# A change to a kernel

A Trainium2 kernel in raw Bass. Each change is traced through the code before it is run; then its result is given, and at the end why.

## The inputs

From the reference program:

~~~python
D_MODEL = 1024
BATCH = 1
SEQ = 256
DEPTH = 1
HEAD_DIM = 64
MIX_WIDTH = D_MODEL
ATTN_HEADS = 6
ATTN_KV_HEADS = 2
ATTN_GROUP = ATTN_HEADS // ATTN_KV_HEADS
ATTN_WIDTH = ATTN_HEADS * HEAD_DIM
ATTN_KV_WIDTH = ATTN_KV_HEADS * HEAD_DIM
WINDOW = 128
BLOCK_Q = 128
N_BUCKETS = 32
MAX_EXACT = N_BUCKETS // 2
MAX_DISTANCE = WINDOW
RWKV_HEADS = 6
RWKV_HEAD_DIM = 64
RWKV_WIDTH = RWKV_HEADS * RWKV_HEAD_DIM
D_DECAY_LORA = 32
D_AAA_LORA = 32
D_MV_LORA = 16
D_GATE_LORA = 64
RWKV_SHIFT_COLS = 3 * RWKV_WIDTH + D_DECAY_LORA + D_AAA_LORA + D_GATE_LORA
MEM_TOKENS = 256
MEM_HEADS = 4
MEM_WIDTH = MIX_WIDTH - ATTN_WIDTH - RWKV_WIDTH
IN_BASE = ATTN_WIDTH + 2 * ATTN_KV_WIDTH + RWKV_SHIFT_COLS + MEM_WIDTH
D_FF = 2816
CONV_WIDTH = 3
EPS = 1e-6
GN_EPS = 64e-5
L2_EPS = 1e-12
MOBA_HEADS = 8
MOBA_HEAD_DIM = 64
MOBA_BLOCK = 256
MOBA_TOPK = 3
MOBA_Q_CHUNK = 64
DIFF_HEADS = 4
DIFF_HEAD_DIM = 64
ATTN_Q_BLOCK = 128
ROPE_THETA = 10000.0
N_GROUPS = 4
EXPERT_TOPK = 2
def setup_inputs(seed=0):
    out = dict(first_inputs(seed))
    for name, value in second_inputs(seed + 1).items():
        if name != "x":
            out[name + "_2"] = value
    return out
def setup_inputs(seed=0):
    import zlib
    import numpy as np
    out = dict(_drawn_inputs(seed))
    spreads = {}
    factors = {'attn_q_norm': 3.748,
     'attn_k_norm': 3.945,
     'attn_sinks': 8.0,
     'rwkv_w2': 2.744,
     'rwkv_k_k': 3.917,
     'rwkv_ln_b': 7.286,
     'mem_norm_g': 5.857,
     'mem_q_norm': 8.0,
     'mem_k_norm': 8.0,
     'conv_b': 3.394,
     'b_ada_2': 3.362,
     'norm1_g_2': 8.0,
     'lambda_q1_2': 8.0,
     'lambda_k1_2': 8.0,
     'lambda_q2_2': 3.106,
     'lambda_k2_2': 7.409,
     'diff_subln_g_2': 8.0,
     'norm2_g_2': 7.447,
     'b_group_2': 8.0,
     'b_expert_2': 22.271,
     'final_g_2': 8.266}
    for name, (base, spread) in spreads.items():
        noise = np.random.default_rng([zlib.crc32(name.encode()), seed]).standard_normal(out[name].shape)
        drawn = base * np.exp(spread * noise) if base else spread * noise
        out[name] = jnp.asarray(drawn.astype(out[name].dtype))
    for name, factor in factors.items():
        out[name] = (out[name] * factor).astype(out[name].dtype)
    return out
~~~

## The kernel

This version passes the check below. Parts that the changes do not touch are left out, as marked.

~~~python
import math
import numpy as np
import concourse.bass as bass
from concourse import mybir
T = 256
D = 1024
NEG = -1.0e30
LAM0 = 0.8 - 0.6 * math.exp(-0.3 * 0)
NSLOT = 32
NE = 32
def const_layout():
    names = [("ident", 128), ("ones", 128), ("perm", 128), ("cos", 256), ("sin", 256),
# ... lines 13 to 15 left out
    at, off = {}, 0
    for n, w in names:
        at[n] = (off, w)
# ... lines 19 to 21 left out
    at, width = const_layout()
# ... lines 23 to 71 left out
PARAMS = [("mix_norm_g", 8), ("mem_norm_g", 8), ("ffn_norm_g", 8), ("norm1_g_2", 8), ("norm2_g_2", 8), ("c_2", 8),
# ... lines 73 to 75 left out
          ("", 44), ("b_ada_2", 48), ("conv_b", 44), ("conv_w", 132)]
END = object()
SEMS = ["par", "par2", "x", "mem", "cst", "cst2", "bias", "gb", "rt", "fg", "out", "done", "go0", "go1", "go2",
        *[f"ring{i}" for i in range(7)],
        "zero", "pc", "par_v", "nsc", "nve", "npe", "nhi", "nlo", "ht1", "ft2", "fs_v", "fs_a",
        "rp", "rp_sb", "shift", "qp", "qk_sb", "bias_mm", "bias_v", "band", "lam", "lam_e",
        "hs_mm", "hs_v", "hs_r", "qk_sq", "qn_mm", "qn", "kb", "cp", "ada_mm", "ada_sb", "ada_sum", "ada", "md",
        *[f"u{i}_{n}" for i in range(3) for n in ("sc", "v", "e", "tr", "pt", "o", "c", "l")],
        "r_z", "r_mm", "r_lt", "r_lo", "r_kk", "r_kp", "r_L", "r_E", "r_AR", "r_bs", "r_T",
        "r_m", "r_x", "r_t", "r_u", "r_rhs", "r_sa",
        "r_y", "r_st", "r_c", "r_n", "wo_mm", "x1",
# ... lines 87 to 93 stand in the diff
        self.n = 0
    def up(self):
        self.n += 1
# ... lines 97 to 99 left out
        self.eng, self.seen = eng, {}
    def wait_ge(self, sem, value):
        if self.seen.get(id(sem), 0) < value:
            self.eng.wait_ge(sem, value)
            self.seen[id(sem)] = value
def block_kernel(nc, A, out):
# ... lines 106 to 112 left out
    MUL, ADD, SUB, MAX, EQ = ALU.mult, ALU.add, ALU.subtract, ALU.max, ALU.is_equal
# ... lines 114 to 117 left out
    with ctx:
# ... lines 119 to 123 left out
        def v(ap, n):
            return ap.rearrange("p (n t) -> p n t", n=n)
        def bc(ap, shape):
            return ap.to_broadcast(shape)
        psum = [ctx.enter_context(nc.psum_tensor(f"ps{i}", [128, 512], F))[:, :] for i in range(8)]
# ... lines 129 to 134 left out
        modc = sb("modc", 27552, 32)
        mods = sb("mods", 27584, 32)
# ... lines 137 to 178 left out
        sg = sb("sg", RB + 7176, 768)
# ... lines 180 to 200 left out
        ht2 = sb("ht2", 49312, 2048)
        junk2 = sb("junk2", 51360, 1024)
        Q = [sb(f"q{i}", 36000 + 1024 * i, 1024) for i in range(6)]
        rt = sb("rt", 42144, 512)
# ... lines 205 to 217 left out
        X2 = sb("x2", 41632, 2048)
# ... lines 219 to 227 left out
        hh = [sb(f"hh{i}", 51376 + 256 * i, 256) for i in range(2)]
        hts = [sb(f"hts{i}", 51888 + 128 * i, 128) for i in range(2)]
        ost = [sb(f"ost{i}", 44008 + 1024 * i, 1024) for i in range(2)]
        C = {n: cst[:, o:o + w] for n, (o, w) in CL.items() if o < CA}
        C.update({n: cst2[:, o - CA:o - CA + w] for n, (o, w) in CL.items() if o >= CA})
        ident, ones = C["ident"], C["ones"]
        def sml(o, n):
            return small[:, o:o + n]
        nss, nrr = sml(0, 12), sml(12, 12)
        lam = sml(24, 6)
        st1 = [sml(30, 12), sml(42, 12)]
# ... lines 239 to 244 stand in the diff
            n_par += cnt
        n_first = gpos[""]
        def col(name, i=0, n=1):
            return par[:, gpos[name] + i:gpos[name] + i + n]
        plist, plist2 = [], []
        for name, cnt in PARAMS:
# ... lines 251 to 253 left out
            if name in ("attn_q_norm", "attn_k_norm", "mem_q_norm", "mem_k_norm"):
                for h in range(2):
                    plist.append((rows[r0 % 128:r0 % 128 + 1, 128 * (r0 // 128) + 64 * h:128 * (r0 // 128) + 64 * h + 64], A[name]))
                continue
            flat = A[name]
            if name == "conv_w":
                flat = flat.rearrange("a i (t p) -> (a i t) p", p=128)
            elif name == "rwkv_r_k":
# ... lines 262 to 265 left out
            while i < cnt:
                r = r0 + i
                m = min(cnt - i, 128 - r % 128)
                (plist2 if r >= 128 else plist).append((rows[r % 128:r % 128 + m, 128 * (r // 128):128 * (r // 128) + 128], flat[i:i + m, :]))
                i += m
        plist2.append((L2[0:32, :], A["rwkv_w2"][0, :, :]))
        plist2.append((L2[32:64, :], A["rwkv_a2"][0, :, :]))
        plist2.append((L2[64:128, :], A["rwkv_g2"][0, :, :]))
        plist2.append((relb[64:96, 0:6], A["rel_bias"]))
# ... lines 275 to 280 stand in the diff
            return (lambda sl: sl[:, at:at + k * n].rearrange("p (k n) -> p k n", k=k)), ap[:, c0:c0 + n].rearrange("(k p) n -> p k n", p=128)
        w_in, w_kv, w_ada = A["w_in"][0, :, :], A["w_mem_kv"][0, :, :], A["w_ada_2"][0, :, :]
        w_o, w_up, w_dn = A["w_out"][0, :, :], A["w_up"][0, :, :], A["w_down"][0, :, :]
        w_in2, w_o2 = A["w_in_2"][0, :, :], A["w_out_2"][0, :, :]
# ... lines 285 to 294 left out
        at = 0
        for name, part in [(("in", 0), wcols(w_in, 640, 512)), (("in", 1), wcols(w_in, 1152, 512)), (("in", 2), wcols(w_in, 1664, 512)),
                           (("in", 3), wcols(w_in, 0, 512)), (("in", 4), wcols(w_in, 512, 128)), (("kv", 0), wcols(w_kv, 0, 512)),
                           *[(("ada", i), wcols(w_ada, 512 * i, 512)) for i in range(12)],
                           *[(("out", i), wcols(w_o, 512 * i, 512)) for i in range(2)]]:
            place(name, at % 3, part)
            at += 1
        late = [*[(("up", i), (wcols(w_up, 256 * i, 256), wcols(w_up, 2816 + 256 * i, 256, 2048))) for i in range(11)],
                *[(("down", i), (wcols(w_dn[512 * i:min(512 * i + 512, 2816), :], 0, 1024),)) for i in range(6)],
                *[(("in2", i), (wcols(w_in2, 512 * i, 512),)) for i in range(10)],
                (("pm", 0), (wcols(A["w_proj_moba_2"][0, :, :], 0, 1024),)), (("pd", 0), (wcols(A["w_proj_diff_2"][0, :, :], 0, 1024),)),
                *[(("out2", i), (wcols(w_o2, 512 * i, 512),)) for i in range(2)]]
# ... lines 307 to 313 stand in the diff
        halves = [(("up", c), chunks["up", c].ap[:, 2048 * z:2048 * z + 2048].rearrange("p (k n) -> p k n", k=8)) for c in range(11) for z in range(2)]
        for c in range(6):
            k = 4 if c < 5 else 2
# ... lines 317 to 325 left out
        def used(name):
# ... lines 327 to 332 left out
            if name[0] == "ada":
# ... lines 334 to 336 left out
            return (s["m_dn"], name[1] + 1) if name[2] == 2 else (s["m_gu"], name[1] + 1)
# ... lines 338 to 343 left out
        def mm(q, o, l, r, start=True, stop=True):
            return q.eng.matmul(o, l, r, start=start, stop=stop, skip_group_check=True)
# ... lines 346 to 349 left out
        def par_pe(q, i, n, b):
            take(q, b)
            q.eng.transpose(psum[b][:, 0:n], rows[0:n, 128 * i:128 * i + 128], ident[0:n, 0:n]).then_inc(s["pc"], 1)
# ... lines 353 to 356 left out
        def norm_sc(q, n, src, rdy, junk):
            e = q.eng
            for h in range(2):
# ... lines 360 to 362 left out
                e.activation(junk, src[:, h, :], ACT.Square, accum_out=nss[:, 2 * n + h:2 * n + h + 1]).then_inc(s["nsc"], 1)
                q.wait_ge(s["nve"], 6 * n + 3 * h + 2)
                e.activation(nss[:, 2 * n + h:2 * n + h + 1], nrr[:, 2 * n + h:2 * n + h + 1], ACT.Sqrt).then_inc(s["nsc"], 1)
        def norm_ve(q, n, src, dst, after=()):
# ... lines 367 to 369 left out
            for h in range(2):
                a, b = nss[:, 2 * n + h:2 * n + h + 1], nrr[:, 2 * n + h:2 * n + h + 1]
                q.wait_ge(s["nsc"], 4 * n + 2 * h + 1)
                e.tensor_scalar(b, a, 1.0 / 1024, 1e-6, MUL, ADD).then_inc(s["nve"], 1)
                q.wait_ge(s["nve"], 6 * n + 3 * h + 1)
# ... lines 375 to 388 stand in the diff
            e = q.eng
            for h in range(2):
                for k in range(0, 8, 4):
# ... lines 392 to 399 left out
        def hi_sc(q, n, src, parts, sem, per):
            for h in range(2):
                for k in range(0, 8, 4):
                    i = 2 * h + k // 4
                    sl = (slice(None), slice(k, k + 4), slice(128 * h, 128 * h + 128))
                    q.wait_ge(s[sem], per * (i + 1))
                    q.eng.activation(v(parts[0], 8)[sl], v(src, 8)[sl], ACT.Copy).then_inc(s["nhi"], 1)
# ... lines 407 to 422 left out
        def rproj_sc(q):
            for i in range(5):
                q.wait_ge(s["rp"], i + 1)
                q.eng.activation(v(pz, 10)[:, 2 * i:2 * i + 2, 1:257], v(psum[i], 2), ACT.Copy).then_inc(s["rp_sb"], 1)
        shv, pzv = v(sh, 10), v(pz, 10)
        def shift_ve(q):
# ... lines 429 to 434 left out
            e.tensor_tensor(shv, shv, bc(col("rwkv_mu", 0, 10).unsqueeze(2), [128, 10, 256]), MUL).then_inc(s["shift"], 1)
# ... lines 436 to 466 left out
        def qkproj_sc(q):
            for i in range(4):
                q.wait_ge(s["qp"], i + 1)
                q.eng.activation(qkv[:, 2 * i:2 * i + 2, :], v(psum[i], 2), ACT.Copy).then_inc(s["qk_sb"], 1)
            q.wait_ge(s["qp"], 5)
            q.eng.activation(va, psum[4][:, 0:256], ACT.Copy).then_inc(s["qk_sb"], 1)
            q.wait_ge(s["qp"], 6)
            q.eng.activation(vm, psum[5], ACT.Copy).then_inc(s["qk_sb"], 1)
# ... lines 475 to 495 left out
        def band_sc(q):
            for i, b in enumerate((4, 5, 7)):
                q.wait_ge(s["bias_mm"], 2 + i)
                q.eng.activation(swb[:, 512 * i:512 * i + 512], psum[b], ACT.Copy).then_inc(s["band"], 1)
# ... lines 500 to 543 left out
        def qknorm_ve(q):
# ... lines 545 to 549 left out
            for i in range(4):
                q.wait_ge(s["qn_mm"], i + 1)
                for h in range(2):
                    e.scalar_tensor_tensor(out=qkv[:, 2 * i + h, :], in0=qkv[:, 2 * i + h, :], scalar=col(GAINS[2 * i + h]),
                                           in1=psum[i][:, 256 * h:256 * h + 256], op0=MUL, op1=MUL).then_inc(s["qn"], 1)
        def kb_sc(q):
            q.wait_ge(s["qn"], 6)
            q.eng.activation(kb[0:64, :], qkv[64:128, 5, :], ACT.Copy).then_inc(s["kb"], 1)
            q.eng.activation(kb[64:128, :], qkv[0:64, 5, :], ACT.Copy).then_inc(s["kb"], 1)
# ... lines 559 to 562 left out
        def cpad_sc(q):
            q.wait_ge(s["cp"], 1)
            q.eng.activation(cpv[:, :, 0:1].rearrange("p k o -> p (k o)"), col("c_2", 0, 8), ACT.Silu).then_inc(s["cp"], 1)
        def ada_pe(q):
            for i in range(12):
                ch = chunks["ada", i]
# ... lines 569 to 575 left out
                t.then_inc(s["ada_mm"], 1)
                yield
                q.wait_ge(s["ada_sb"], i + 1)
# ... lines 579 to 584 stand in the diff
                t.then_inc(s["ada_sum"], 1)
                free[7] = [(s["ada"], i + 1)]
                yield
        def ada_sc(q):
            for i in range(12):
                q.wait_ge(s["ada_mm"], i + 1)
                q.wait_ge(s["ada_sum"], i - 1)
                q.eng.activation(msb[i % 2], psum[7], ACT.Copy).then_inc(s["ada_sb"], 1)
                yield
                yield
        def ada_ve(q):
            for i in range(12):
                yield
                q.wait_ge(s["ada_sum"], i + 1)
                part = i // 2
                if part in (2, 5):
# ... lines 601 to 608 stand in the diff
        A1 = [UNITS[0::2], UNITS[1::2]]
        catv = v(cat, 8)
        bias_v = v(swb, 6)
# ... lines 612 to 614 left out
        def steps(units, of):
            n = [0]
            for kind, *_ in units:
                n.append(n[-1] + of[kind])
# ... lines 619 to 626 left out
        def units1_pe(q, i):
            s_sc, s_tr, s_o = s[f"u{i}_sc"], s[f"u{i}_tr"], s[f"u{i}_o"]
            for j in range(5):
                kind, pr, blk, nk, w, S, P = unit1_of(i, j)
# ... lines 631 to 633 left out
                else:
                    qt, ks = qkv[:, 2 + pr, :], []
                    for h in range(2):
                        ks.append(hrow(qkv[:, 5, :] if (2 * pr + h) // 3 == h else kb, h))
# ... lines 638 to 665 left out
        def units1_ve(q, i):
# ... lines 667 to 669 left out
            for j in range(5):
                kind, pr, blk, nk, w, S, P = unit1_of(i, j)
# ... lines 672 to 703 left out
                e.tensor_tensor(P, P, bc(rc.unsqueeze(2), [128, 2, w]), MUL).then_inc(sv, 1)
                yield
                yield
        def units1_sc(q, i):
            e, se = q.eng, s[f"u{i}_e"]
            st = st1[i]
            for j in range(5):
                kind, pr, blk, nk, w, S, P = unit1_of(i, j)
# ... lines 712 to 722 left out
                e.activation(PT_[i][:, 0:2 * w], psum[2 * i][:, 0:2 * w], ACT.Copy).then_inc(s[f"u{i}_pt"], 1)
                yield
                q.wait_ge(s[f"u{i}_o"], j + 1)
                e.activation(catv[:, (6 if kind == "mem" else 0) + pr, 128 * blk:128 * blk + 128], psum[2 * i + 1][:, 0:128], ACT.Copy).then_inc(s[f"u{i}_c"], 1)
# ... lines 727 to 908 left out
        def rwkv_sc(q):
# ... lines 910 to 912 left out
            e.activation(lt[32:64, :], shv[32:64, 9, :], ACT.Copy).then_inc(s["r_lt"], 1)
            e.activation(lt[64:128, :], shv[64:128, 9, :], ACT.Sigmoid).then_inc(s["r_lt"], 1)
            for z, (p0, k_, dst, bn) in enumerate(LORA):
                for i in range(3):
                    q.wait_ge(s["r_mm"], RN["lo", z, i])
                    o, b = v3(dst)[:, i, :], rbank("lo", z, i)[:, 0:256]
                    if bn:
                        e.activation(o, b, ACT.Sigmoid, bias=col(bn, i)).then_inc(s["r_lo"], 1)
                    else:
                        e.activation(o, b, ACT.Copy).then_inc(s["r_lo"], 1)
# ... lines 923 to 938 left out
            for c in range(2):
                q.wait_ge(s["r_mm"], RN["vt", c])
                e.activation(VT[:, 384 * c:384 * c + 384], rbank("vt", c)[:, 0:384], ACT.Copy).then_inc(s["r_T"], 1)
            q.wait_ge(s["r_AR"], 8)
            for z, dst in enumerate((BT, KT_)):
                q.wait_ge(s["r_mm"], RN["bt", z])
                e.activation(dst, rbank("bt", z)[:, 0:384], ACT.Copy).then_inc(s["r_T"], 1)
            yield
            for c in range(2):
# ... lines 948 to 950 left out
                for o in range(2):
                    e.activation(rhs_b.rearrange("p (n o k) -> p n o k", n=3, o=2)[:, :, o, :], v3(rbank("rhs", c, o)[:, 0:192]), ACT.Copy).then_inc(s["r_rhs"], 1)
                yield
                q.wait_ge(s["r_mm"], RN["sa", c])
                e.activation(sa_b, rbank("sa", c)[:, 0:384], ACT.Copy).then_inc(s["r_sa"], 1)
# ... lines 956 to 960 left out
        def rwkv_ve(q):
# ... lines 962 to 981 left out
            e.tensor_scalar(sg, sg, -math.exp(-0.5), None, MUL).then_inc(s["r_L"], 1)
# ... lines 983 to 1009 left out
            for c in range(2):
# ... lines 1011 to 1019 left out
                for z in range(2):
# ... lines 1021 to 1027 left out
                    for i in range(3):
                        xz = XZv[:, 3 * z + i, :, :]
                        e.tensor_tensor(xz, xz, bc(ident.unsqueeze(1), [128, 2, 128]), ADD).then_inc(s["r_x"], 1)
# ... lines 1031 to 1070 left out
            for i in range(3):
# ... lines 1072 to 1075 left out
                e.tensor_scalar(y, y, col("rwkv_ln_w", i), col("rwkv_ln_b", i), MUL, ADD).then_inc(s["r_n"], 1)
# ... lines 1077 to 1125 left out
        def split_sc(q, j):
            if j >= len(halves):
                return
            name, src = halves[j]
            q.wait_ge(*chunks[name].tok)
            q.wait_ge(*(half_done(j - 2) if j > 1 else (s["r_n"], 8)))
            for ks in ksplit(j):
                q.eng.activation(half_w(j)[0][:, ks, :], src[:, ks, :], ACT.Copy).then_inc(s["hi"], 1)
        def split_ve(q, j):
            if j >= len(halves):
                return
            src, w = halves[j][1], half_w(j)
            for z, ks in enumerate(ksplit(j)):
                q.wait_ge(s["hi"], 2 * j + z + 1)
                q.eng.tensor_tensor(w[1][:, ks, :], src[:, ks, :], w[0][:, ks, :].bitcast(F), SUB).then_inc(s["split"], 1)
# ... lines 1141 to 1148 left out
        def fshift_ve(q, n, dst, gcol, shift, parts=None):
            for h in range(2):
                for z in range(2):
                    i = 2 * h + z
                    if z == 0:
# ... lines 1154 to 1157 left out
                        t.then_inc(s["fs_v"], 1)
# ... lines 1159 to 1162 left out
        def fshift_sc(q, n, dst, gcol, shift, parts=None):
            for h in range(2):
                for z in range(2):
                    i = 2 * h + z
                    o = v(dst, 8)[:, 4 * z:4 * z + 4, 128 * h:128 * h + 128]
                    if z == 1:
                        q.wait_ge(s["npe"], 4 * n + i + 1)
                        q.wait_ge(s["md"], 2)
# ... lines 1171 to 1173 left out
                        t.then_inc(s["fs_a"], 1)
                    if parts is not None:
                        q.wait_ge(s["fs_a" if z else "fs_v"], 2 * (n - 3) + h + 1)
                        q.eng.activation(v(parts[0], 8)[:, 4 * z:4 * z + 4, 128 * h:128 * h + 128], o, ACT.Copy).then_inc(s["nhi"], 1)
# ... lines 1178 to 1190 left out
        def up_sc(q):
            e = q.eng
            for i in range(11):
                U, Uc = v(Uz[i % 2], 4), v(Ub[i % 2], 4)
                for z in range(2):
# ... lines 1196 to 1200 left out
                    e.activation(U[:, 2 * z:2 * z + 2, 2:258], v(psum[UBANK[j]], 2), ACT.Copy).then_inc(s["u_ev"], 1)
                for n, g in enumerate((2 * i, 2 * i + 1, 22 + 2 * i, 23 + 2 * i)):
                    q.wait_ge(s["u_ev"], 2 * i + n // 2 + 1)
                    e.activation(Uc[:, n, :], U[:, n, 2:258], ACT.Identity, scale=col("conv_w", 88 + g), bias=col("conv_b", g)).then_inc(s["u_c"], 1)
# ... lines 1205 to 1207 left out
                e.activation(ap_[0][:, 2 * i:2 * i + 2, :], Uc[:, 0:2, :], ACT.Copy).then_inc(s["a_hi"], 1)
        def up_ve(q):
            e = q.eng
            for i in range(11):
# ... lines 1212 to 1214 left out
                for n, g in enumerate((2 * i, 2 * i + 1, 22 + 2 * i, 23 + 2 * i)):
                    q.wait_ge(s["u_c"], 4 * i + n + 1)
                    e.scalar_tensor_tensor(out=Uc[:, n, :], in0=U[:, n, 1:257], scalar=col("conv_w", 44 + g), in1=Uc[:, n, :], op0=MUL, op1=ADD).then_inc(s["u_v"], 1)
                    q.wait_ge(s["u_v"], 9 * i + 2 * n + 1)
                    e.scalar_tensor_tensor(out=Uc[:, n, :], in0=U[:, n, 0:256], scalar=col("conv_w", g), in1=Uc[:, n, :], op0=MUL, op1=ADD).then_inc(s["u_v"], 1)
# ... lines 1220 to 1224 left out
        def down_pe(q):
            for b in DB:
                take(q, b)
            def part(c, h, z):
# ... lines 1229 to 1233 left out
            for c in range(5):
                q.wait_ge(s["a_lo"], 2 * c + 2)
                for z in range(2):
                    q.wait_ge(s["split"], 2 * (22 + 2 * c + z) + 2)
                    part(c, 0, z)
                    part(c, 1, z).then_inc(s["half_mm"], 1)
            q.wait_ge(s["a_lo"], 11)
            for h in range(2):
                for z in range(2):
                    q.wait_ge(s["split"], 2 * (32 + z) + 2)
                    part(5, h, z).then_inc(s["dn_mm"], 1)
# ... lines 1245 to 1253 left out
                    o = x[:, h, 512 * z:512 * z + 512]
                    q.wait_ge(s["dn_mm"], 2 * h + z + 1)
                    q.eng.tensor_tensor(o, psum[DB[2 * h + z]], o, ADD).then_inc(s["x_ffn"], 1)
# ... lines 1257 to 1263 stand in the diff
        ROPE = {0: 0, 1: 2, 3: 4, 4: 6}
        PKEYS = []
        for c in range(3):
            for z in range(2):
                PKEYS.append(("p", 2 * c + z))
                if 2 * c + z in (1, 2, 3, 4):
                    PKEYS.append(("ro", 2 * c + z - 1))
        PBANK = {k: n % 8 for n, k in enumerate(PKEYS)}
        PKEYS = []
        for c in range(3, 10):
            for z in range(2):
                PKEYS.append(("p", 2 * c + z))
                if 2 * c + z in (7, 8, 9, 10):
                    PKEYS.append(("ro", 2 * c + z - 1 - 2))
        PBANK.update({k: 6 + n % 2 for n, k in enumerate(PKEYS)})
# ... lines 1279 to 1306 left out
        def proj2_sc(q, cs, at):
            for c in cs:
                for z in range(2):
# ... lines 1310 to 1320 left out
                    q.eng.activation(o, v(b, 2), ACT.Copy).then_inc(s["q_ev"], 1)
# ... lines 1322 to 1401 left out
        def units2_ve(q, i, at):
# ... lines 1403 to 1405 left out
            for j in range(len(A2[i])):
# ... lines 1407 to 1435 left out
                if kind == "moba":
                    sl = (slice(None), pr, slice(128 * blk, 128 * blk + 128))
                    q.wait_ge(s[f"u{i}_c"], U0[i] + j + 1)
                    e.tensor_tensor(omv[1][sl], psum[2 * i + 1][:, 0:128], omv[0][sl].bitcast(F), SUB).then_inc(s[f"u{i}_l"], 1)
                yield
        def units2_sc(q, i, at):
            e = q.eng
            st = st2[i]
            for j in range(len(A2[i])):
# ... lines 1445 to 1456 left out
                e.activation(PT2[i][:, 0:n], psum[2 * i][:, 0:n], ACT.Copy).then_inc(s[f"u{i}_pt"], 1)
# ... lines 1458 to 1460 left out
                e.activation(o, psum[2 * i + 1][:, 0:128], ACT.Copy).then_inc(s[f"u{i}_c"], 1)
# ... lines 1462 to 1488 left out
        def mix_sc(q):
# ... lines 1490 to 1495 left out
            for i in range(4):
                q.wait_ge(s["od_n"], 2 * i + 1)
                e.activation(odv[0][:, i, :], ODv[:, i, :], ACT.Copy).then_inc(s["od_hi"], 1)
            for n in range(0, 8, 2):
                q.wait_ge(s["mg_v"], 6 + n)
                e.activation(mgr[0][:, 256 * n:256 * n + 512], mg[:, 256 * n:256 * n + 512], ACT.Copy).then_inc(s["mg_hi"], 1)
                if n % 4 == 2:
                    split_sc(q, 58 + n // 4)
        def mix_ve(q):
# ... lines 1505 to 1509 left out
            e.tensor_scalar(g8, col("diff_subln_g_2"), 1.0 - LAM0, None, MUL).then_inc(s["od_sq"], 1)
# ... lines 1511 to 1567 left out
        w36v = v(w36, 8)
        lgv = v(lg, 2)
        rw = Count()
# ... lines 1571 to 1578 stand in the diff
        def rget(n):
            o = ro[0]
            ro[0] += 2 * n
            return v(RT[:, o:o + 2 * n], 2)
        mxg, ohg, ktg, kmg, nmg, eeg, gw = rget(1), rget(4), rget(4), rget(1), rget(1), rget(4), rget(1)
        em, of = rget(32), rget(4)
# ... lines 1585 to 1587 left out
        def router_pe(q):
            q.wait_ge(s["fs_v"], 4)
            q.wait_ge(s["fs_a"], 4)
            q.wait_ge(s["rt"], 64)
            take(q, 4)
            for h in range(2):
                for k in range(8):
                    t = mm(q, psum[4][:, 36 * h:36 * h + 36], v(ht3, 8)[:, k, 128 * h:128 * h + 128], w36v[:, k, :], k == 0, k == 7)
# ... lines 1596 to 1600 left out
            mm(q, b[:, 32:64], ones, Aa[:, 0, :], True, False)
            mm(q, b[:, 32:64], C["SU"], Aa[:, 1, :], False, True)
            mm(q, b[:, 64:96], ones, Aa[:, 0, :], True, False)
            mm(q, b[:, 64:96], ones, Aa[:, 1, :], False, True).then_inc(s["rt_mm"], 1)
            free[4] = free[5] = [(s["rt_w"], 2)]
        def router_ve(q):
            e, sv = q.eng, s["rt_v"]
            def first_max(src, n, key, dst, mx, kt, km):
                q.wait_ge(sv, rw.n)
                e.tensor_reduce(mx, src, AX.X, MAX).then_inc(sv, rw.up())
                q.wait_ge(sv, rw.n)
                e.tensor_tensor(kt, src, bc(mx, [128, 2, n]), EQ).then_inc(sv, rw.up())
# ... lines 1613 to 1619 left out
            q.wait_ge(s["rt"], 64)
# ... lines 1621 to 1661 left out
        def router_sc(q):
            e = q.eng
            for n, (src, nm, ee, zz) in enumerate(((lgv[:, :, 0:4], nmg, eeg, gw), (em, nm1, ee1, zz1))):
                q.wait_ge(s["rt_n"], n + 1)
                for i in range(2):
                    e.activation(ee[:, i, :], src[:, i, :], ACT.Exp, bias=nm[:, i, :], accum_out=zz[:, i, :]).then_inc(s["rt_e"], 1)
        Pv = Pb.rearrange("p (b e s) -> p b e s", b=2, e=32)
# ... lines 1669 to 1676 stand in the diff
                ORDER += [("w", i, g) for i in range(2) for g in range(2)]
            if e_ < 24 and e_ % 8 in (2, 3, 4, 5):
                ORDER += [("g", 8 * (e_ // 8 + 1) + k) for k in range(2 * (e_ % 8) - 4, 2 * (e_ % 8) - 2)]
        ROT = {k: 4 + n % 4 for n, k in enumerate(ORDER)}
        def moe_sp(q, table):
            for e_ in range(NE):
                for z in range(3):
# ... lines 1684 to 1686 left out
                    for dst, src in ch.parts:
                        q.eng.dma_start(dst(ch.ap), src).then_inc(ch.tok[0], 16)
        def moe_pe(q, table, first):
            fr = {b: list(free[b]) if first else [] for b in range(8)}
            def bank(b):
                for w in fr[b]:
                    q.wait_ge(*w)
                return psum[b]
            def gather(n):
                b = ROT["g", n]
                o = bank(b)[:, 0:256]
# ... lines 1698 to 1704 stand in the diff
                for i in range(2):
                    q.wait_ge(s["m_pw_v"], i + 1)
                    for g in range(2):
                        b = ROT["w", i, g]
                        bank(b)
                        for z in range(4):
                            t = q.eng.transpose(psum[b][:, 128 * z:128 * z + 128], ost[i][:, 512 * g + 128 * z:512 * g + 128 * z + 128], ident)
                        t.then_inc(s["m_pw_t"], 1)
                        fr[b] = [(s["m_pw"], 2 * i + g + 1)]
            def gate_up(e_):
# ... lines 1715 to 1726 left out
                t.then_inc(s["m_gu"], 1)
                fr[b] = [(s["m_hh"], e_ + 1)]
            def down(e_):
# ... lines 1730 to 1748 stand in the diff
                q.wait_ge(s["m_os_a"], 8 * g + 8)
                q.wait_ge(s["m_os_v"], 8 * g + 8)
                q.wait_ge(s["m_pw"], 4)
# ... lines 1752 to 1771 left out
        def moe_sc(q):
            e = q.eng
            def gather(n):
# ... lines 1775 to 1780 left out
                e.activation(xgv[n // 8 % 2][:, k, :], psum[ROT["g", n]][:, 0:256], ACT.Identity, scale=mods[:, 8 + k:9 + k],
                             bias=modc[:, 16 + k:17 + k]).then_inc(s["m_xg_a"], 1)
# ... lines 1783 to 1790 left out
            for e_ in range(NE):
                if e_ + 1 < NE:
                    gate_up(e_ + 1)
                if e_ == 0:
                    for n in range(4):
                        q.wait_ge(s["m_pw_t"], n + 1)
                        e.activation(PwTv[:, 4 * (n % 2):4 * (n % 2) + 4, 128 * (n // 2):128 * (n // 2) + 128], v(psum[ROT["w", n // 2, n % 2]], 4),
                                     ACT.Copy).then_inc(s["m_pw"], 1)
                if e_ < 24 and e_ % 8 in (2, 3, 4, 5):
                    for k in range(2 * (e_ % 8) - 4, 2 * (e_ % 8) - 2):
# ... lines 1801 to 1807 stand in the diff
                q.wait_ge(s["m_pw_t"], 4)
                for j in (1, 3):
                    e.activation(ost[g % 2][r:r + 32, 256 * j:256 * j + 256], psum[7][32 * j:32 * j + 32, 0:256], ACT.Copy).then_inc(s["m_os_a"], 1)
        def moe_ve(q, first):
# ... lines 1812 to 1817 left out
            for i in range(2):
                e.tensor_tensor(Pv[:, i, :, :], bc(rk[:, i, :].unsqueeze(2), [128, 32, 32]), bc(C["iota"].unsqueeze(1), [128, 32, 32]), EQ).then_inc(s["m_P"], 1)
            def gather(n):
# ... lines 1821 to 1826 left out
                e.tensor_scalar(xgv[n // 8 % 2][:, k, :], psum[ROT["g", n]][:, 0:256], mods[:, 8 + k:9 + k], modc[:, 16 + k:17 + k], MUL, ADD).then_inc(s["m_xg_v"], 1)
            def gate_up(e_):
                i = e_ % 2
                q.wait_ge(s["m_sg"], e_ + 1)
                q.wait_ge(s["m_tr"], e_ - 1)
                e.tensor_tensor(hh[i][0:64, :], psum[4 + e_ % 2][64:128, 0:256], sgl[i][0:64, :], MUL).then_inc(s["m_hh"], 1)
# ... lines 1833 to 1835 left out
            for e_ in range(NE):
                if e_ + 1 < NE:
                    gate_up(e_ + 1)
                if e_ == 0:
                    q.wait_ge(s["m_P"], 2)
                    for i in range(2):
                        e.tensor_tensor(v(ost[i], 32), Pv[:, i, :, :], bc(Ww[:, i, :].unsqueeze(2), [128, 32, 32]), MUL).then_inc(s["m_pw_v"], 1)
# ... lines 1843 to 1848 stand in the diff
                q.wait_ge(s["m_pw_t"], 4)
                for j in (0, 2):
                    e.tensor_copy(ost[g % 2][r:r + 32, 256 * j:256 * j + 256], psum[7][32 * j:32 * j + 32, 0:256]).then_inc(s["m_os_v"], 1)
# ... lines 1852 to 1859 left out
        class Again:
            def __init__(self, n, part):
                self.ap, self.parts = slot[n % 6], (part,)
                self.tok = s[f"ring{n % 6}"], 16 * (n // 6 + 1)
                self.before = None
                if n >= 6:
                    b = n - 6
                    self.before = (s["m_dn"] if b % 3 == 2 else s["m_gu"], b // 3 + 1)
        again = {("ex", e_, z): Again(3 * e_ + z, part) for e_ in range(NE) for z, part in enumerate(expert_parts(e_))}
        def rounds(q, body, me):
# ... lines 1870 to 1872 left out
            with eng.If(n > NSLOT):
                with eng.Fori(NSLOT, n, NSLOT):
                    if me is None:
                        eng.wait_ge(s["done"], 3)
                        for name in SEMS:
                            if name.startswith("m_") or name.startswith("ring"):
# ... lines 1879 to 1907 left out
        def _(e):
            q = Queue(e)
            e.dma_start(x, A["x"].rearrange("a (b p) d -> p (a b) d", p=128)).then_inc(s["x"], 16)
            e.dma_start(cst, A["consts"][:, 0:CA]).then_inc(s["cst"], 16)
            q.wait_ge(s["par"], N_PAR)
            for ch in chunks.values():
# ... lines 1914 to 1921 left out
                for dst, src in ch.parts:
                    e.dma_start(dst(ch.ap), src).then_inc(ch.tok[0], 16)
            rounds(q, lambda w: moe_sp(w, again), None)
            e.dma_start(Pb[:, 0:1024], A["final_g_2"].rearrange("(a d) -> a d", a=1).to_broadcast([128, 1024])).then_inc(s["fg"], 16)
# ... lines 1926 to 1929 left out
        def _(e):
            q = Queue(e)
            for d, src in plist:
                e.dma_start(d, src).then_inc(s["par"], 16)
            e.dma_start(v(Xm, 2), A["mem"].rearrange("a (b p) d -> p (a b) d", p=128)).then_inc(s["mem"], 16)
            e.dma_start(cst2, A["consts"][:, CA:CW]).then_inc(s["cst2"], 16)
# ... lines 1936 to 1968 left out
        def _(e):
# ... lines 1970 to 1994 left out
            q.wait_ge(s["md"], 2)
# ... lines 1996 to 2009 left out
        def _(e):
            q = Queue(e)
            for d, src in plist2:
                e.dma_start(d, src).then_inc(s["par2"], 16)
            e.memset(pzv[:, :, 0:1], 0.0).then_inc(s["zero"], 1)
            bias_gp(q)
            e.dma_start(gb[0], bc(A["b_ada_2"][:, 2048:3072], [128, 1024])).then_inc(s["gb"], 16)
            e.dma_start(gb[1], bc(A["b_ada_2"][:, 5120:6144], [128, 1024])).then_inc(s["gb"], 16)
# ... lines 2018 to 2023 left out
        def _(e):
# ... lines 2025 to 2028 left out
            feat_pe(q, 0, Xn, lambda i: (s["ht1"], i + 1))
            feat_pe(q, 1, Xn, lambda i: (s["ht1"], i + 5))
# ... lines 2031 to 2041 left out
            feat_pe(q, 2, xn2, lambda i: (s["ft2"], i + 1))
            up_pe(q)
            down_pe(q)
            feat_pe(q, 3, xn2, lambda i: (s["fs_a" if i % 2 else "fs_v"], i // 2 + 1))
            at = [-1]
            for _ in proj2_pe(q, (0, 1, 2), at):
                pass
# ... lines 2049 to 2055 stand in the diff
_INS = ["x", "mem", "rel_bias", "mix_norm_g", "w_in", "attn_q_norm", "attn_k_norm", "attn_sinks", "rwkv_mu", "rwkv_w0",
        "rwkv_w2", "rwkv_a0", "rwkv_a2", "rwkv_g2", "rwkv_k_k", "rwkv_k_a", "rwkv_r_k", "rwkv_ln_w", "rwkv_ln_b",
        "mem_norm_g", "w_mem_kv", "mem_q_norm", "mem_k_norm", "w_out", "ffn_norm_g", "w_up", "conv_w", "conv_b", "w_down",
        "c_2", "w_ada_2", "b_ada_2", "norm1_g_2", "w_in_2", "lambda_q1_2", "lambda_k1_2", "lambda_q2_2", "lambda_k2_2",
        "diff_subln_g_2", "w_proj_moba_2", "w_proj_diff_2", "w_out_2", "norm2_g_2", "w_group_2", "b_group_2", "w_expert_2",
        "b_expert_2", "w_gate_2", "w_up_2", "w_down_2", "final_g_2"]
# ... lines 2062 to 2074 left out
~~~

## The check

Each version is built for the chip and then run in the instruction-level simulator with its race detector on. The run must end, and the outputs must be finite and agree with the reference within bounds. A version can fail by a data race, a semaphore race, a deadlock, NaN or inf, wrong values, a read of memory that it has not written, or a refusal by the build. The simulator fills memory that was never written with NaN and refuses most reads of bytes that still belong to an earlier tile.

## Change 1, to the kernel above

~~~diff
--- before.py
+++ after.py
@@ -87,7 +87,7 @@
         "hi", "split", "half_mm", "u_z", "u_ev", "u_c", "u_v", "u_s", "a_hi", "a_lo", "dn_mm", "x_ffn", "q_ev", "rope_mm", "rope",
         "od_sq", "sig", "mg_mm", "mg_v", "mg_hi", "mg_lo", "od_mm", "od_n", "od_hi", "o2_mm", "x_mix",
         "rt_mm", "rt_v", "rt_n", "rt_e", "rt_w",
-        *["m_" + n for n in ("P", "g_mm", "xg_v", "xg_a", "pw_v", "pw_t", "pw", "gu", "sg", "hh", "tr", "ht",
+        *["m_" + n for n in ("P", "g_mm", "xg_v", "xg_a", "pw_v", "pw_t", "pw", "gu", "sg", "hh", "tr", "ht", "ht2",
                                                 "dn", "os_a", "os_v", "cb", "y")], "m_rk", "f_a", "f_v"]
 class Count:
     def __init__(self):
@@ -239,6 +239,7 @@
         st2 = [sml(54, 12), sml(66, 12), sml(78, 12)]
         Lm, eM = sml(90, 12), sml(102, 6)
         g8, cntf, cnti = sml(108, 1), sml(109, 1), sml(110, 1)
+        pk = sml(120, 24)
         gpos, n_par = {}, 0
         for name, cnt in PARAMS:
             gpos[name] = n_par
@@ -275,6 +276,8 @@
         plist2.append((sink[:, 0:6], bc(A["attn_sinks"], [128, 6])))
         for i, name in enumerate(("lambda_q1_2", "lambda_k1_2", "lambda_q2_2", "lambda_k2_2")):
             plist2.append((lamv[:, 64 * i:64 * i + 64], bc(A[name], [128, 64])))
+        for i, vec in enumerate((A["norm2_g_2"], A["b_ada_2"][:, 3072:4096], A["b_ada_2"][:, 4096:5120])):
+            plist2.append((pk[:, 8 * i:8 * i + 8], vec.rearrange("a (p k) -> (a p) k", p=128)))
         N_PAR, N_PAR2 = 16 * len(plist), 16 * len(plist2)
         def wcols(ap, c0, n, at=0):
             k = ap.shape[0] // 128
@@ -307,7 +310,7 @@
         for i, (name, parts) in enumerate(late):
             place(name, (3, 0, 1, 2)[i % 4], *parts)
         def expert_parts(e):
-            return [wcols(A["w_gate_2"][0, e, :, :], 0, 512), wcols(A["w_up_2"][0, e, :, :], 0, 512), wcols(A["w_down_2"][0, e, :, :], 0, 1024)]
+            return [((lambda sl: v(sl, k)), A[n][0, e, :, :].rearrange("(p k) n -> p k n", p=128)) for n, k in (("w_gate_2", 8), ("w_up_2", 8), ("w_down_2", 4))]
         for e_ in range(NE):
             for z, part in enumerate(expert_parts(e_)):
                 place(("ex", e_, z), (2, 3, 0, 1, 6, 4, 5)[(3 * e_ + z) % 7], part)
@@ -375,14 +378,14 @@
                 e.reciprocal(b, b).then_inc(s["nve"], 1)
                 q.wait_ge(s["nsc"], 4 * n + 2 * h + 2)
                 e.tensor_scalar(v(dst, 2)[:, h, :], src[:, h, :], a, None, MUL).then_inc(s["nve"], 1)
-        def feat_pe(q, n, src, freed):
+        def feat_pe(q, n, src, freed, cols=lambda a, k: a[:, 128 * k:128 * k + 128]):
             for h in range(2):
                 q.wait_ge(s["nve"], 6 * n + 3 * h + 3)
                 for k in range(0, 8, 4):
                     b = 4 * (n % 2) + 2 * h + k // 4
                     take(q, b)
                     for i in range(4):
-                        t = q.eng.transpose(psum[b][:, 128 * i:128 * i + 128], v(src, 2)[:, h, 128 * (k + i):128 * (k + i) + 128], ident)
+                        t = q.eng.transpose(psum[b][:, 128 * i:128 * i + 128], cols(v(src, 2)[:, h, :], k + i), ident)
                     t.then_inc(s["npe"], 1)
                     free[b] = [freed(2 * h + k // 4)]
         def feat_ve(q, n, dst, gcol, sem, parts=None):
@@ -579,6 +582,9 @@
                 m = msb[i % 2]
                 if i // 2 in (2, 5):
                     t = mm(q, psum[7], ones, m)
+                elif i // 2 in (3, 4):
+                    for k in range(8):
+                        t = mm(q, psum[7][64 * (i % 2):64 * (i % 2) + 64, k:k + 1], m.rearrange("p (n k) -> p k n", k=8)[:, k, :], ones[:, 0:1])
                 else:
                     for g in range(4):
                         t = mm(q, psum[7][:, g:g + 1], m[:, 128 * g:128 * g + 128], ones[:, 0:1])
@@ -601,8 +607,11 @@
                     q.wait_ge(s["gb"], 32)
                     o = gb[part == 5][:, 512 * (i % 2):512 * (i % 2) + 512]
                     q.eng.tensor_tensor(o, psum[7], o, ADD).then_inc(s["ada"], 1)
+                elif part in (3, 4):
+                    ps, z = slice(64 * (i % 2), 64 * (i % 2) + 64), 8 * (part - 2)
+                    q.eng.tensor_tensor(modc[ps, 8 + z:16 + z], psum[7][ps, 0:8], pk[ps, z:z + 8], ADD).then_inc(s["ada"], 1)
                 else:
-                    o = {0: 0, 1: 8, 3: 16, 4: 24}[part] + 4 * (i % 2)
+                    o = 8 * part + 4 * (i % 2)
                     q.eng.tensor_tensor(modc[:, o:o + 4], psum[7][:, 0:4], col("b_ada_2", 4 * i, 4), ADD).then_inc(s["ada"], 1)
                 yield
         UNITS = [("mem", pr, blk) for pr in range(2) for blk in range(2)] + [("win", pr, blk) for pr in range(3) for blk in range(2)]
@@ -1257,7 +1266,7 @@
         def mods_ve(q):
             q.wait_ge(s["ada"], 12)
             q.eng.scalar_tensor_tensor(out=mods[:, 0:8], in0=modc[:, 8:16], scalar=1.0, in1=col("norm1_g_2", 0, 8), op0=ADD, op1=MUL).then_inc(s["md"], 1)
-            q.eng.scalar_tensor_tensor(out=mods[:, 8:16], in0=modc[:, 24:32], scalar=1.0, in1=col("norm2_g_2", 0, 8), op0=ADD, op1=MUL).then_inc(s["md"], 1)
+            q.eng.scalar_tensor_tensor(out=mods[:, 8:16], in0=modc[:, 24:32], scalar=1.0, in1=pk[:, 0:8], op0=ADD, op1=MUL).then_inc(s["md"], 1)
         GMv = v(GM, 16)
         Qv = [v(t, 4) for t in Q]
         rtv = v(rt, 2)
@@ -1571,8 +1580,8 @@
         def router_gp(q):
             e = q.eng
             q.wait_ge(s["mg_lo"], 4)
-            e.dma_start(w36v[:, :, 0:4], A["w_group_2"][0, :, :].rearrange("(k p) n -> p k n", p=128)).then_inc(s["rt"], 16)
-            e.dma_start(w36v[:, :, 4:36], A["w_expert_2"][0, :, :].rearrange("(k p) n -> p k n", p=128)).then_inc(s["rt"], 16)
+            e.dma_start(w36v[:, :, 0:4], A["w_group_2"][0, :, :].rearrange("(p k) n -> p k n", p=128)).then_inc(s["rt"], 16)
+            e.dma_start(w36v[:, :, 4:36], A["w_expert_2"][0, :, :].rearrange("(p k) n -> p k n", p=128)).then_inc(s["rt"], 16)
             e.dma_start(b36[:, 0:4], bc(A["b_group_2"], [128, 4])).then_inc(s["rt"], 16)
             e.dma_start(b36[:, 4:36], bc(A["b_expert_2"], [128, 32])).then_inc(s["rt"], 16)
         ro = [0]
@@ -1669,8 +1678,8 @@
         PwTv = v(PwT, 8)
         xgv = [v(g, 8) for g in xg]
         X2v = v(X2, 2)
-        ALLOT = {}
-        n_rot = 0
+        def every(a, k):
+            return a.rearrange("p (n k) -> p k n", k=8)[:, k, :]
         ORDER = [("g", k) for k in range(8)]
         for e_ in range(NE):
             if e_ == 0:
@@ -1698,7 +1707,7 @@
                 qu, k = n // 8, n % 8
                 q.wait_ge(s["m_P"], 2)
                 for i in range(2):
-                    t = mm(q, o, X2v[:, i, 128 * k:128 * k + 128], Pv[:, i, 8 * qu:8 * qu + 8, :].rearrange("p e s -> p (e s)"), i == 0, i == 1)
+                    t = mm(q, o, every(X2v[:, i, :], k), Pv[:, i, 8 * qu:8 * qu + 8, :].rearrange("p e s -> p (e s)"), i == 0, i == 1)
                 t.then_inc(s["m_g_mm"], 1)
                 fr[b] = [(s["m_xg_v" if k % 2 else "m_xg_a"], n // 2 + 1)]
             def weights():
@@ -1730,19 +1739,21 @@
                 i = e_ % 2
                 q.wait_ge(s["m_hh"], e_ + 1)
                 bank(6)
-                for c in range(2):
-                    t = q.eng.transpose(psum[6][:, 64 * c:64 * c + 64], hh[i][0:64, 128 * c:128 * c + 128], ident[0:64, 0:64])
+                for k in range(4):
+                    for z in range(2):
+                        hr = hh[i][32 * z:32 * z + 32, :].rearrange("p (n k) -> p k n", k=4)
+                        t = q.eng.transpose(psum[6][0:64, 128 * z + 32 * k:128 * z + 32 * k + 32], hr[:, k, :], ident[32 * z:32 * z + 32, 32 * z:32 * z + 32])
                 t.then_inc(s["m_tr"], 1)
-                fr[6] = [(s["m_ht"], e_ + 1)]
+                fr[6] = [(s["m_ht"], e_ + 1), (s["m_ht2"], e_ + 1)]
                 cd = table["ex", e_, 2]
                 wd = v(cd.ap, 4)
                 q.wait_ge(s["m_ht"], e_ + 1)
+                q.wait_ge(s["m_ht2"], e_ + 1)
                 q.wait_ge(*cd.tok)
                 bank(7)
                 for f in range(4):
-                    o = 64 * (f % 2) + 32 * (f // 2)
                     for j in range(4):
-                        t = mm(q, psum[7][32 * j:32 * j + 32, 0:256], hts[i][:, o:o + 32], wd[:, f, 256 * j:256 * j + 256], f == 0, f == 3)
+                        t = mm(q, psum[7][32 * j:32 * j + 32, 0:256], hts[i][:, 32 * f:32 * f + 32], wd[:, f, 256 * j:256 * j + 256], f == 0, f == 3)
                 t.then_inc(s["m_dn"], 1)
                 fr[7] = [(s["m_os_a"], 2 * e_ + 2), (s["m_os_v"], 2 * e_ + 2)]
             def combine(g):
@@ -1801,7 +1812,7 @@
                         gather(8 * (e_ // 8 + 1) + k)
                 q.wait_ge(s["m_tr"], e_ + 1)
                 q.wait_ge(s["m_dn"], e_ - 1)
-                e.activation(hts[e_ % 2], psum[6][:, 0:128], ACT.Copy).then_inc(s["m_ht"], 1)
+                e.activation(hts[e_ % 2][0:64, :], psum[6][0:64, 0:128], ACT.Copy).then_inc(s["m_ht"], 1)
                 g, r = e_ // 4, 32 * (e_ % 4)
                 q.wait_ge(s["m_dn"], e_ + 1)
                 q.wait_ge(s["m_cb"], g - 1)
@@ -1843,6 +1854,9 @@
                 if e_ < 24 and e_ % 8 in (2, 3, 4, 5):
                     for k in range(2 * (e_ % 8) - 4, 2 * (e_ % 8) - 2):
                         gather(8 * (e_ // 8 + 1) + k)
+                q.wait_ge(s["m_tr"], e_ + 1)
+                q.wait_ge(s["m_dn"], e_ - 1)
+                e.tensor_copy(hts[e_ % 2][64:128, :], psum[6][0:64, 128:256]).then_inc(s["m_ht2"], 1)
                 g, r = e_ // 4, 32 * (e_ % 4)
                 q.wait_ge(s["m_dn"], e_ + 1)
                 q.wait_ge(s["m_cb"], g - 1)
@@ -2049,7 +2063,7 @@
             weave(proj2_pe(q, range(3, 10), at), [(units2_pe(q, i, at), 0.9) for i in range(3)])
             mix_pe(q)
             out2_pe(q)
-            feat_pe(q, 4, X2, lambda i: (s["fs_a" if i % 2 else "fs_v"], 2 + i // 2 + 1))
+            feat_pe(q, 4, X2, lambda i: (s["fs_a" if i % 2 else "fs_v"], 2 + i // 2 + 1), every)
             router_pe(q)
             moe_pe(q, chunks, True)
             rounds(q, lambda w: moe_pe(w, again, False), 2)
~~~

### Trace

1. The hunks in order:
- SEMS gains `m_ht2`.
- `pk = sml(120, 24)` is new in `small`. Three DMAs on `par2` fill it with `norm2_g_2` and with `b_ada_2` 3072:4096 and 4096:5120.
- `expert_parts` uses `"(p k) n -> p k n"` and new destination lambdas.
- `feat_pe` gains `cols`.
- `ada_pe` and `ada_ve` treat parts 3 and 4 separately, in bank 7, `modc` and `pk`.
- `mods_ve` reads `pk[:, 0:8]`.
- The `w36v` loads change row order.
- `ALLOT` and `n_rot` go and `every` comes; `gather` uses it.
- `down` does eight small transposes into bank 6 and waits on `m_ht2`.
- ACT fills `hts[0:64]` and DVE fills `hts[64:128]`, both from bank 6.
- `feat_pe(4)` passes `every`.

2. Does the new channel order agree everywhere? `every(a, k)` picks columns 8n+k, so partition n of feature tile k holds channel 8n+k. Weight rows under `"(p k)"` are 8p+k, both for the router and for gate/up. The gather scale `mods[:, 8+k]` and bias `modc[:, 16+k]` need channel 8p+k at partition p. All sides meet if steps 3 and 4 hold.

3. Ada parts 3 and 4. For i=6, part 3, local column c is channel c, and the lhsT columns 8n+k give 64 outputs at partitions 0:64, column k. For i=7 the channel is 512+c, so the partition is 64+c//8, and the output goes to 64:128. DVE writes `modc[ps, 8+z:16+z]` with z=8, which is 16:24, adding `pk[.., 8:16]`, the bias from 3072. For i=8 and 9, z=16 gives 24:32 with `pk[.., 16:24]`, the bias from 4096. For i=0..3, `8*part` gives 0 and 8, as before. Each matmul starts and stops on its own, and a cleared bit does not change data already written. The values are right.

4. Is `pk` written before it is read? `N_PAR2` is computed after the three appends, so it includes them. The waits on `par2` are in omitted lines. `b_ada_2` rows fall in the `plist2` region, which DVE already consumes through the parameter transposes; that is indirect support only. The width of `small` is also declared in an omitted line, so whether 144 columns fit cannot be formed.

5. `expert_parts`: `lambda sl: v(sl, k)` captures the comprehension's `k`, and is called later as `dst(ch.ap)`. By then k is 4 for all three matrices. For gate/up the destination is therefore [128, 4, 1024], while the source, evaluated at once, is [128, 8, 512]. Do bytes move wrongly? Source rows 8p..8p+7 of 512 form 4096 contiguous elements, and the destination row is 4096 contiguous elements. `v(cd.ap, 4)` with columns up to 1023 shows that the slot is 4096 wide. The linear order is the same, so the values would be right. Whether the builder insists on equal shapes is shown by no printed line; this stays a possible refusal.

6. The hidden-feature order. `hh[32z+t, c]` holds feature 256z+c. With c=4n+k the feature is 4(64z+n)+k, so it belongs at `hts[64z+n, 32k+t]`. The transpose of `hr[:, k, :]`, [32, 64], lands at `psum[6][0:64, 128z+32k:+32]`. For z=0, k=0 that is columns 0:32; for z=1, k=3 it is 224:256. ACT copies 0:128 to partitions 0:64 and DVE copies 128:256 to partitions 64:128. `down` uses `hts[:, 32f:32f+32]` against `wd` row 4p+f. The numbers agree. The identity slice starts at partition 32z like its data, so the operands are legal.

7. Slot reuse and progress for `hts`. At e_=0 the waits on `m_dn` are -1 and pass. At e_=5, both writers wait for `m_dn` ≥ 4, so the down matmuls of expert 3 have read `hts[1]`. At e_=31 the wait is for 30. PE issues `m_tr` before it waits on `m_ht` and `m_ht2`, and both evacuations precede the evacuators' waits on `m_dn` e_+1. No cycle appears. The name starts with `m_`, so the reset loop for later rounds includes it.

8. Do eight transposes collide among themselves? z=0 uses row tile 0 and z=1 row tile 32, and both write bank 6, quadrants 0 and 1. The Trainium skill's PSUM page says different row tiles must not write one bank and quadrant at the same time. The inner loop alternates the row tiles with no wait between them. Only the end increments `m_tr`. This is an exposed hazard on the chip, though whether the detector follows row tiles is unclear.

9. Now the two evacuations of bank 6. ACT: `q.wait_ge(s["m_tr"], e_ + 1)`, `q.wait_ge(s["m_dn"], e_ - 1)`, then it reads `psum[6][0:64, 0:128]`. DVE: the same two waits, then it reads `psum[6][0:64, 128:256]`. At e_=0 both are released by `m_tr` = 1; at e_=5 both by `m_tr` = 6; at e_=31 both by 32. Does either wait on the other's counter? ACT does not wait on `m_ht2`, and DVE does not wait on `m_ht`; only PE waits on both. The earlier `m_hh` chain ends before `m_tr`, so it orders neither copy after the other.

10. Disjoint columns do not help: the Trainium skill's PSUM page states that two different engines on one bank and 32-partition quadrant collide even when both only read, and at disjoint columns. Both copies cover quadrants 0 and 1 of bank 6. By contrast, the bank 7 evacuations split by quadrant: ACT takes j=1,3 and DVE takes j=0,2. Before the change ACT alone read bank 6. The suspicion stands: an unordered bank conflict repeated for each expert.

11. The remaining places. `feat_pe(4)` passes `every`, defined before the block bodies run; the other calls use the default. `fr[6]` names both readers, so the next transposes follow both copies. The removed `ALLOT` and `n_rot` have no printed use.

12. Ranking: the ACT and DVE reads of bank 6 have no order in any round, and both start on the same increment. The row-tile writes of step 8 point the same way. A shape refusal from step 5 would come earlier, but nothing printed establishes such a check, and the element counts match. The forecast is a PSUM bank conflict on bank 6 at the first expert.

Verdict before the run: it fails with a data race (chance of passing: 23 in 100).

### Result

The version failed with a data race.

~~~text
PsumBankConflict: PSUM bank conflict (core 0): PE WRITE(ps6) and the earlier PE WRITE(ps6) both use PSUM bank 6, partitions 0-31, and nothing orders them: the earlier instruction is PE instruction #3800 and engine PE is only synchronized with PE instructions through #3795. PSUM collision: two Tensor Engine matmuls from different row tiles (stationary operands at SBUF partitions 0 and 32, tiling mode 32x128) write the same PSUM bank quadrant (partitions 0-63 and 0-63) without ordering. The PE array runs different row tiles of one tiling mode concurrently; on trn2 this is NRT error 1004 (PSUM_COLLISION) at 4 or more fp32 columns per matmul and silently wrong sums at 1-2 columns.
Prior Instruction I-8628 :  PE Matmult wait:S[s_m_pw]>=3 out=[dt.float32@ps6_set:[[512, 64], [1, 32]]] in=[dt.float32@cst_55_set:[[2432, 32], [1, 32]], dt.float32@hh0_177_set:[[256, 32], [4, 64]]] start_tensor_calc=True stop_tensor_calc=True is_transpose=True tile_size=(32, 64) tile_position=(0, 0) 
Current Instruction I-8629 :  PE Matmult out=[dt.float32@ps6_set+128:[[512, 64], [1, 32]]] in=[dt.float32@cst_55_set+77856:[[2432, 32], [1, 32]], dt.float32@hh0_177_set+8192:[[256, 32], [4, 64]]] start_tensor_calc=True stop_tensor_calc=True is_transpose=True tile_size=(32, 64) tile_position=(32, 0) 
~~~

## Trying a fix

Step 8 found it: I-8628 and I-8629 are the `z=0` and `z=1` transposes at `k=0`, row tiles 0 and 32, both writing partitions 0-63 of `ps6`. The repair must separate their quadrants, and also those of the ACT and DVE reads of step 9.

~~~diff
--- before.py
+++ after.py
@@ -1743,5 +1743,5 @@
                     for z in range(2):
                         hr = hh[i][32 * z:32 * z + 32, :].rearrange("p (n k) -> p k n", k=4)
-                        t = q.eng.transpose(psum[6][0:64, 128 * z + 32 * k:128 * z + 32 * k + 32], hr[:, k, :], ident[32 * z:32 * z + 32, 32 * z:32 * z + 32])
+                        t = q.eng.transpose(psum[6][64 * z:64 * z + 64, 32 * k:32 * k + 32], hr[:, k, :], ident[32 * z:32 * z + 32, 32 * z:32 * z + 32])
                 t.then_inc(s["m_tr"], 1)
                 fr[6] = [(s["m_ht"], e_ + 1), (s["m_ht2"], e_ + 1)]
@@ -1857,5 +1857,5 @@
                 q.wait_ge(s["m_tr"], e_ + 1)
                 q.wait_ge(s["m_dn"], e_ - 1)
-                e.tensor_copy(hts[e_ % 2][64:128, :], psum[6][0:64, 128:256]).then_inc(s["m_ht2"], 1)
+                e.tensor_copy(hts[e_ % 2][64:128, :], psum[6][64:128, 0:128]).then_inc(s["m_ht2"], 1)
                 g, r = e_ // 4, 32 * (e_ % 4)
                 q.wait_ge(s["m_dn"], e_ + 1)
~~~

Row tile 0 now writes quadrants 0 and 1, row tile 32 quadrants 2 and 3. ACT reads the first pair and DVE the second, so both conflicts close without a new wait. Feature 4(64z+n)+k still reaches partition 64z+n, column 32k+t, and counts are unchanged. The remaining risks are the unprinted combine order around the `m_ht2` wait, a column-tile rule for position (32, 64), and a value error that the race hid. Chance of passing: 87 in 100.

The patched version was refused by the build.

~~~text
DOES NOT COMPILE: (Matmult: I-8629)Source Kernel "kernel:"File "kernel.py",line 1745 [INTERNAL_ERROR] [NCC_IBIR151] PSUM partition on transpose matrix multiplication outputs must be 0, got partition 64 instead!
[cut]
~~~

### A second try, on top of the first

The first cause stands, but its patch fell short: the build refused it before the race check. NCC_IBIR151 at I-8629 says that a transpose output in PSUM must start at partition 0 and got 64, which is `psum[6][64 * z:64 * z + 64, ...]` at `z=1`. The transposes must therefore share quadrants 0 and 1, so their row tiles must agree. `hh[i][0:64, :]` holds both halves: one 64-row transpose of columns 4n+k, with the identity of the code before change 1, puts feature 4(64z+n)+k of token t at `psum[6][n, 64k+32z+t]`. ACT needs z=0 and DVE z=1 of the same quadrants, so step 9's unordered reads need an order. DVE can wait for `m_ht` at e_+1, which follows the ACT copy. PE already waits for both counters.

~~~diff
--- before.py
+++ after.py
@@ -1741,7 +1741,6 @@
                 bank(6)
                 for k in range(4):
-                    for z in range(2):
-                        hr = hh[i][32 * z:32 * z + 32, :].rearrange("p (n k) -> p k n", k=4)
-                        t = q.eng.transpose(psum[6][64 * z:64 * z + 64, 32 * k:32 * k + 32], hr[:, k, :], ident[32 * z:32 * z + 32, 32 * z:32 * z + 32])
+                    hr = hh[i][0:64, :].rearrange("p (n k) -> p k n", k=4)
+                    t = q.eng.transpose(psum[6][0:64, 64 * k:64 * k + 64], hr[:, k, :], ident[0:64, 0:64])
                 t.then_inc(s["m_tr"], 1)
                 fr[6] = [(s["m_ht"], e_ + 1), (s["m_ht2"], e_ + 1)]
@@ -1813,5 +1812,5 @@
                 q.wait_ge(s["m_tr"], e_ + 1)
                 q.wait_ge(s["m_dn"], e_ - 1)
-                e.activation(hts[e_ % 2][0:64, :], psum[6][0:64, 0:128], ACT.Copy).then_inc(s["m_ht"], 1)
+                e.activation(v(hts[e_ % 2][0:64, :], 4), v(psum[6][0:64, 0:256], 4)[:, :, 0:32], ACT.Copy).then_inc(s["m_ht"], 1)
                 g, r = e_ // 4, 32 * (e_ % 4)
                 q.wait_ge(s["m_dn"], e_ + 1)
@@ -1857,5 +1856,6 @@
                 q.wait_ge(s["m_tr"], e_ + 1)
                 q.wait_ge(s["m_dn"], e_ - 1)
-                e.tensor_copy(hts[e_ % 2][64:128, :], psum[6][64:128, 0:128]).then_inc(s["m_ht2"], 1)
+                q.wait_ge(s["m_ht"], e_ + 1)
+                e.tensor_copy(v(hts[e_ % 2][64:128, :], 4), v(psum[6][0:64, 0:256], 4)[:, :, 32:64]).then_inc(s["m_ht2"], 1)
                 g, r = e_ // 4, 32 * (e_ % 4)
                 q.wait_ge(s["m_dn"], e_ + 1)
~~~

Every transpose starts at PSUM partition 0 and uses one row tile, so neither message should return. The new wait orders the DVE read after the ACT read, and `fr[6]` orders later writes after both. ACT needs nothing from `m_ht2` before `m_ht`, so no cycle forms there. Four blocks of 64 columns fit the bank. The remaining risk is a later fault, in values or in unprinted lines, that the race hid. Chance of passing: 88 in 100.

The patched version passed the check.

The run confirms that the patch cures the fault: one row tile writes bank 6, and DVE reads after ACT; the patched version was not run on a chip. The new wait gives up the overlap of the two copies. Two sentences of the tries are too strong. The first try says that the repair "must separate their quadrants", but the passing patch keeps quadrants 0 and 1: it uses one row tile for the writes and orders the reads. The second try says "so their row tiles must agree", but transposes from two row tiles may write two different banks, or one may wait for the other. A plain matmul against the identity may also start its output at partition 64, as the plain matmuls in `ada_pe` do. The lambda in `expert_parts` still binds `k` late and deserves mending.

## Why change 1 failed

The deciding rule is in the message and on the Trainium skill's PSUM page: TensorE writes from different row tiles of one tiling mode may not share a bank and quadrant unless ordered, and TensorE issue order does not cover them. Before the change both transposes took the 64 rows `hh[i][0:64, ...]` from one row position, and ACT alone read bank 6. A chip would be harmed: each write has 32 fp32 columns, and the page measured error 1004 at 4 or more.

The trace in hindsight. The forecast was right. Step 8 holds the reported cause, but step 12 ranked the ACT and DVE reads of steps 9 and 10 ahead of it. The result settles step 8's doubt: the detector does follow row tiles. It also settles step 5's doubt about a build refusal, since the failing version was built and ran into `down(0)`. The second fault, ACT and DVE reading the same quadrants on the same `m_tr` value, is real by the PSUM page, but no run reported it: the transposes stopped the first run, the build refused the first try, and the patched version orders the reads. Step 4 rested on left-out lines for the `par2` wait and the width of `small`; the pass of the patched version bears both out, and with them the values of step 5 and the `hts` layout of step 6; the PSUM columns of step 6 were replaced by the second try.

To carry over. When a transpose or matmul is split into pieces of one tiling mode whose operands start at different 32-partition rows, check that pieces with no wait or explicit drain between them write different PSUM banks or, for plain matmuls, quadrants; different columns are not enough.
